# A change to a kernel

A Trainium2 kernel in Tile for eight cores. Each change is traced through the code before it is run; then its result is given, and at the end why.

## The inputs

From the reference program:

~~~python
D_MODEL = 1024
BATCH = 1
SEQ = 256
DEPTH = 4
N_MIXERS = 3
PLE_DIM = 256
D_FF = 4 * D_MODEL
EPS = 1e-6
NEG_INF = -1e30
S5_GROUP = 16
S5_GROUPS = D_MODEL // S5_GROUP
S5_STATE = 64
S5_CHUNK = 128
FOX_HEADS = 16
FOX_HEAD_DIM = D_MODEL // FOX_HEADS
FOX_IN = 3 * D_MODEL + FOX_HEADS
Q_BLOCK = 128
GLA_HEADS = 4
GLA_KD = D_MODEL // 2
GLA_VD = D_MODEL
GLA_DK = GLA_KD // GLA_HEADS
GLA_DV = GLA_VD // GLA_HEADS
GLA_RANK = 16
GLA_GATE_NORM = 16.0
GLA_CHUNK = 64
GLA_IN = 2 * GLA_KD + 2 * GLA_VD + GLA_RANK
N_A = (DEPTH + 2) // 3
N_B = (DEPTH + 1) // 3
N_C = DEPTH // 3
kernel_name = "hybrid_s5_fox_gla_trunk"
~~~

The reference program's inputs, by name, type and shape, before any split over the cores:

~~~text
x: bfloat16 [1, 256, 1024]
p: bfloat16 [4, 1, 256, 256]
norm_mix: bfloat16 [4, 1024]
norm_mlp: bfloat16 [4, 1024]
norm_ple: bfloat16 [4, 1024]
s5_w_in: bfloat16 [2, 1024, 1024]
s5_lam_re: bfloat16 [2, 64, 64]
s5_lam_im: bfloat16 [2, 64, 64]
s5_log_dt: bfloat16 [2, 64]
s5_b_re: bfloat16 [2, 64, 64, 16]
s5_b_im: bfloat16 [2, 64, 64, 16]
s5_c_re: bfloat16 [2, 64, 16, 64]
s5_c_im: bfloat16 [2, 64, 16, 64]
s5_d: bfloat16 [2, 1024]
s5_w_glu: bfloat16 [2, 1024, 2048]
s5_w_out: bfloat16 [2, 1024, 1024]
fox_w_in: bfloat16 [1, 1024, 3088]
fox_b_f: bfloat16 [1, 16]
fox_w_out: bfloat16 [1, 1024, 1024]
gla_w_in: bfloat16 [1, 1024, 3088]
gla_w_g2: bfloat16 [1, 16, 512]
gla_b_g: bfloat16 [1, 512]
gla_norm: bfloat16 [1, 1024]
gla_w_out: bfloat16 [1, 1024, 1024]
mlp_w1: bfloat16 [4, 1024, 4096]
mlp_w2: bfloat16 [4, 4096, 1024]
ple_proj: bfloat16 [4, 256, 1024]
ple_gate: bfloat16 [4, 1024, 1024]
final_norm: bfloat16 [1024]
~~~

## The kernel

This version passes the check below. Parts that the changes do not touch are left out, as marked.

~~~python
import heapq
import math
import concourse.bass as bass
from concourse import mybir
BF = mybir.dt.bfloat16
F32 = mybir.dt.float32
HF = mybir.dt.float16
ACT = mybir.ActivationFunctionType
ALU = mybir.AluOpType
AX = mybir.AxisListType
ALL = ("core_a", "core_b", "hbm")
D = 1024
EPS = 1e-6
L = 4
NCH = 128 // L
MAGIC = 12582912.0
# ... lines 17 to 21 left out
PI_IN = 3.1415925
# ... lines 23 to 60 left out
WINDOW, WARM = 3.4, 3000
LAT = 0.16
TABLES = {ACT.Exp: (0,), ACT.Tanh: (0, 11), ACT.Gelu_apprx_tanh: (11,), ACT.Softplus: (24,), ACT.Sin: (30,)}
class Fut:
    def __init__(self):
        self.set, self.v = False, None
class Task:
    def __init__(self, gen, t, bias):
# ... lines 69 to 75 stand in the diff
        self.n = math.prod(sh[1:])
        self.f32 = name == "matmul" and ins[-1].dtype == F32
        self.held = name == "matmul" and not kw.get("stop", True)
        self.sbuf16 = all(str(x.dtype) != str(F32) for x in list(outs) + list(ins))
        self.scaled = not isinstance(kw.get("scale", 1.0), (int, float)) or kw.get("bias") is not None
# ... lines 81 to 101 left out
        self.K, self.eng, self.k = K, eng, key
# ... lines 103 to 111 left out
class Kernel:
    def __init__(self, tc, ins, outs, cp, wp, rp, sp, pp):
        self.tc, self.nc, self.ins, self.out = tc, tc.nc, ins, outs[0]
        self.cp, self.wp, self.rp, self.sp, self.pp_ = cp, wp, rp, sp, pp
        self.hres = [None, None]
        self.W, self.pieces, self.chain = {}, [], []
        self.now, self.link = 0.0, 0.0
        self.side, self.uses, self.slots = False, {}, {}
        self.gens, self.futs = [], {}
        self.slot, self.rot, self.wr, self.rd = {}, {}, {}, {}
        self.free = dict.fromkeys(("pe", "dve", "act", "pool"), 0.0)
        self.actset, self.last_pe = None, None
        self.cols, self.warming = [], False
        nc = tc.nc
        E = self.e = type("Engines", (), {})()
        E.tensor, E.vector = Engine(self, nc.tensor, "pe"), Engine(self, nc.vector, "dve")
        E.scalar, E.gpsimd, E.sync = Engine(self, nc.scalar, "act"), Engine(self, nc.gpsimd, "pool"), nc.sync
    def spawn(self, gen, dt=0.0, bias=0.0):
        self.gens.append(Task(gen, self.now + dt, bias))
        return self.gens[-1]
    def loop(self):
        while self.gens:
            best = None
            for i, t in enumerate(self.gens):
                r = self.start_of(t)
                if r is None:
                    continue
                sticky = 0 if t is self.last_pe and isinstance(t.op, Op) and t.op.eng == "pe" else 1
# ... lines 140 to 146 stand in the diff
            _, t, s = best
            self.now = max(self.now, s - t.bias) if t.bias else max(self.now, s)
            self.step(t, s)
# ... lines 150 to 172 left out
    def ready(self, op):
# ... lines 174 to 177 left out
        for k in op.wk:
            e, end = self.wr.get(k, (None, 0.0))
            if e != op.eng:
                r = max(r, end + LAT)
            for e, end in self.rd.get(k, {}).items():
                if e != op.eng:
                    r = max(r, end + LAT)
        return r
# ... lines 186 to 192 stand in the diff
        if op.name == "send":
            self.free[op.eng] = s + 0.1
            b = max(s + 0.6, self.link)
            self.link = b + op.wire
            end = b + op.wire + 0.35
        else:
            self.free[op.eng] = end
        for k in op.rk:
            d = self.rd.setdefault(k, {})
            d[op.eng] = max(d.get(op.eng, 0.0), end if op.name != "send" else s + 1.2)
        for k in op.wk:
# ... lines 204 to 214 stand in the diff
    def key(self, ap):
        n = ap.name if isinstance(ap.name, str) else ap.name()
        return self.slot.get(n, n)
    def seen(self, tile, t):
        self.wr[self.key(tile[:])] = ("dma", t)
    def fut(self, *key):
        if key not in self.futs:
            self.futs[key] = Fut()
        return self.futs[key]
    def set(self, f, v=None):
# ... lines 225 to 230 stand in the diff
        self.slot[t[:].name] = f"{tag}#{n % bufs}"
        return t
    def bank(self, h, shape, dt=F32):
        return self.slotted(self.pp_, shape, dt, f"A{h}", 2, f"bank{h}")
    def sbank(self, shape, dt=F32):
        return self.slotted(self.pp_, shape, dt, "S", 1, "sbank")
    def side_lock(self):
        while self.side:
            yield 0.3
        self.side = True
    def wk(self, name, shape, dt=HF, bufs=1, tag=None):
        return self.slotted(self.sp, shape, dt, tag or name, bufs, name)
    def plan_w(self, name, src, kt, cols, step, tag=None, bufs=1):
# ... lines 244 to 246 left out
    def plan(self, name, shape, parts, tag=None, bufs=1):
        cell = {}
        def piece(i, last):
            def go(force):
# ... lines 251 to 257 left out
                ks, sub, src = parts[i]
# ... lines 259 to 274 left out
    def feed(self, n=1000, force=False):
        for _ in range(n):
            if not self.pieces:
                return
            ins = self.pieces[0](force)
            if ins is None:
                return
            self.pieces.pop(0)
            after = self.chain[-NDEPTH] if len(self.chain) >= NDEPTH else self.anchor
            if after is not None:
                self.tc.add_manual_dep(ins.ins, after.ins.name, SYNC, reason="pace the loads")
            self.chain.append(ins)
    anchor, wt = None, 0.0
    def w(self, name):
        while name not in self.W:
# ... lines 290 to 296 left out
    def plan_weights(self):
        ins, nc = self.ins, self.nc
        pid = nc.sync.partition_id()
        own = bass.ds(pid * 128, 128)
        def glu(j, nm):
            src = ins["s5_w_glu"][j].rearrange("(k p) (z c) -> p k z c", p=128, z=2)
            self.plan("glu" + nm, [128, 8, 2, 128],
                      [(slice(k, k + 2), z, src[:, k:k + 2, z, own]) for z in (1, 0) for k in range(0, 8, 2)], tag="glu")
        def mlp(l):
            self.plan_w(f"w1_{l}", ins["mlp_w1"][l], 8, 512, 1, tag="w1", bufs=2)
            self.plan(f"w2_{l}", [128, 4, 1024], [
                (k, slice(n, n + 512), ins["mlp_w2"][l].rearrange("(k p) f -> p k f", p=128)[:, k, n:n + 512])
                for k in range(4) for n in (0, 512)], tag="w2", bufs=2)
            self.plan(f"p{l}", [128, 2, 256], [(None, None, ins["p"][l, 0].rearrange("(h t) f -> t h f", h=2))], tag="p", bufs=2)
            self.plan_w(f"proj{l}", ins["ple_proj"][l], 2, 128, 2, tag="proj", bufs=2)
            self.plan_w(f"gate{l}", ins["ple_gate"][l], 8, 128, 2, tag="gate", bufs=2)
        self.plan_w("s5in0", ins["s5_w_in"][0], 8, 128, 2, tag="s5in")
        glu(0, "0")
        self.plan_w("s5out0", ins["s5_w_out"][0], 8, 128, 2, tag="s5out")
        mlp(0)
        fw = ins["fox_w_in"][0].rearrange("(k p) c -> p k c", p=128)
        self.plan("foxf", [128, 8, 2], [(None, None, fw[:, :, bass.ds(pid * 2 + 3 * D, 2)])])
        fq = ins["fox_w_in"][0][:, 0:3 * D].rearrange("(k p) (s c) -> p k s c", p=128, s=3)
        self.plan("foxqkv", [128, 8, 3, 128], [(slice(k, k + 2), s, fq[:, k:k + 2, s, own]) for s in range(3) for k in range(0, 8, 2)])
        self.plan_w("foxout", ins["fox_w_out"][0], 8, 128, 2)
        mlp(1)
        gw = ins["gla_w_in"][0].rearrange("(k p) c -> p k c", p=128)
        hd = pid // 2
        self.plan("glag", [128, 8, 16], [(None, None, gw[:, :, 3072:3088])])
        self.plan("glag2", [16, 128], [(None, None, ins["gla_w_g2"][0])])
        offs = (hd * 128, hd * 128 + 512, pid * 128 + 2048)
        self.plan("glaqkr", [128, 8, 3, 128], [(slice(k, k + 2), s, gw[:, k:k + 2, bass.ds(o, 128)])
                                               for s, o in enumerate(offs) for k in range(0, 8, 2)])
        offs = (pid * 128 + 1024, hd * 512 - pid * 128 + (1024 + 128))
        self.plan("glav", [128, 8, 2, 128], [(slice(k, k + 2), s, gw[:, k:k + 2, bass.ds(o, 128)])
                                             for s, o in enumerate(offs) for k in range(0, 8, 2)])
        self.plan_w("glaout", ins["gla_w_out"][0], 8, 128, 2)
        mlp(2)
        self.plan_w("s5in3", ins["s5_w_in"][1], 8, 128, 2, tag="s5in")
        glu(1, "3")
        self.plan_w("s5out3", ins["s5_w_out"][1], 8, 128, 2, tag="s5out")
        mlp(3)
    def run(self):
# ... lines 340 to 370 stand in the diff
                sy.dma_start(out=vrB[4:8, :], in_=ins["norm_ple"][:, :])
                sy.dma_start(out=vrB[8:9, :], in_=ins["final_norm"].rearrange("(o f) -> o f", o=1))
# ... lines 373 to 378 stand in the diff
            g.memset(ones_f[:], 1.0)
            idf = self.idf = cp.tile([128, 128], F32, name="idf")
            g.affine_select(idf[:], ones_f[:], pattern=[[1, 128]], compare_op=ALU.is_equal, fill=0.0, base=0, channel_multiplier=-1)
            self.ident = cp.tile([128, 128], BF, name="ident")
            v.tensor_copy(out=self.ident[:], in_=idf[:])
            self.idh = cp.tile([128, 128], HF, name="idh")
# ... lines 385 to 387 left out
            self.fill = cp.tile([128, 512], BF, name="fill")
            v.memset(self.fill[:], 1.0)
            self.mhalf = cp.tile([128, 1], F32, name="mhalf")
            v.memset(self.mhalf[:], -0.5)
            self.io5 = cp.tile([128, 5], F32, name="io5")
            for k in range(5):
# ... lines 394 to 407 stand in the diff
            self.msem = self.ssem = 0
            outs = [t[:] for r in self.ring + self.sring for t in r]
            with self.tc.collective(replica_groups=[list(range(8))], shared_outs=outs, sems=NMAIN + NSMALL) as cc:
                self.cc = cc
                self.S5 = [None, None]
# ... lines 413 to 423 stand in the diff
        for l in range(4):
            for nm in ("mix", "mlp", "ple"):
                print("vt", h, nm, l, round(self.now, 1))
                if h == 0:
                    self.set(self.fut("start", nm, l))
                if nm == "mlp":
                    yield from self.mlp_layer(l, h)
                elif nm == "ple":
                    yield from self.ple_layer(l, h)
                elif l == 1:
                    yield from self.fox_layer(h)
                elif l == 2:
                    yield from self.gla_layer(h)
                else:
                    yield from self.s5_layer(l // 3, l, h)
    def send(self, h, src, small=False, a2a=False):
# ... lines 440 to 448 left out
        def go():
# ... lines 450 to 455 left out
            inc = cc.remote_dma_broadcast_einops(dst[:], src, remote_sem=sem, **pat)
# ... lines 457 to 461 left out
    def send_h(self, h, hg, sq_src, want):
        H = yield from self.send(h, hg[:])
        N = {k: Fut() for k in ("ms", "rc", "rs")}
        self.spawn(self.norm(h, sq_src, want, N))
        self.H[h], self.N[h] = H, N
    H, N = [None, None], [None, None]
    def norm(self, h, new, want, N):
        nc = self.e
        sq = self.wk(f"sq{h}", [128, 128], BF)
        yield nc.scalar.activation(out=sq[:], in_=new[:], func=ACT.Square)
        ps = self.R[h][0:1, 1, :]
        yield self.mm(ps, self.ones[:, 0:1], sq[:], True, True)
        row = self.wk(f"row{h}", [1, 128], F32)
        yield nc.scalar.copy(out=row[:], in_=ps)
        parts = yield from self.send(h, row[:], small=True)
        ps = self.R[h][:, 1, 0:1]
        yield self.mm(ps, parts[:], self.ones_f[:8, 0:1], True, True)
        ms = self.wk(f"ms{h}", [128, 1], F32, bufs=2)
        yield nc.vector.tensor_scalar(out=ms[:], in0=ps, scalar1=SC * SC / D, scalar2=EPS * SC * SC, op0=ALU.mult, op1=ALU.add)
        self.set(N["ms"], ms)
        if "rc" in want or "rs" in want:
# ... lines 483 to 485 left out
            if "rs" in want:
                ps = yield from self.row_of(h, rc)
                self.set(N["rs"], ps)
    def row_of(self, h, rc):
        ps = self.R[h][:, 0, :]
# ... lines 491 to 495 left out
        yield v.scalar_tensor_tensor(out=hg[:], in0=ps, scalar=g, in1=self.hpg[h][:], op0=ALU.mult, op1=ALU.add)
        new = self.wk(f"hres{h}", [128, 128], F32, bufs=2)
        yield v.tensor_tensor(out=new[:], in0=ps, in1=self.hres[h][:], op=ALU.add)
# ... lines 499 to 503 left out
        yield self.e.scalar.activation(out=t[:], in_=(hres or self.hres[h])[:], func=ACT.Copy, scale=g)
        self.hpg[h] = t
    def startup_x(self):
        nc, cp = self.e, self.cp
        v = nc.vector
        ps = self.bank(0, [128, 2, 128], BF)
        for h in range(2):
            yield nc.tensor.transpose(ps[:, h, :], self.xo[:, h, :], self.ident[:])
        vps = self.bank(1, [128, 6], BF)
        yield nc.tensor.transpose(vps[:], self.vrA[:], self.ident[:6, :6])
        self.vA = cp.tile([128, 6], F32, name="vA")
        yield v.tensor_copy(out=self.vA[:], in_=vps[:])
        self.vAs = cp.tile([128, 6], F32, name="vAs")
        yield v.tensor_scalar(out=self.vAs[:], in0=vps[:], scalar1=SC, scalar2=None, op0=ALU.mult)
        self.gmix = lambda l: self.vAs[:, l:l + 1]
        self.s5d = lambda j: self.vA[:, 4 + j:5 + j]
        for h in range(2):
            hr = self.wk(f"hres{h}", [128, 128], F32, bufs=2)
            yield nc.scalar.copy(out=hr[:], in_=ps[:, h, :])
            self.hres[h] = hr
            hg = self.wk(f"hg{h}", [128, 128], bufs=2)
            ins = yield v.tensor_scalar(out=hg[:], in0=ps[:, h, :], scalar1=self.gmix(0), scalar2=None, op0=ALU.mult)
            yield from self.send_h(h, hg, hr, ("rs",))
            self.set(self.fut("x", h))
        self.rest_of_loads(ins)
    def late_consts(self):
        nc, cp = self.e, self.cp
# ... lines 531 to 535 left out
        yield v.tensor_copy(out=self.vB[:], in_=vps[:])
        self.vBs = cp.tile([128, 11], F32, name="vBs")
        yield v.tensor_scalar(out=self.vBs[:], in0=vps[:], scalar1=SC, scalar2=None, op0=ALU.mult)
# ... lines 539 to 542 left out
        yield v.tensor_scalar(out=self.gnh[:], in0=self.vB[:, 9:10], scalar1=0.5, scalar2=None, op0=ALU.mult)
        self.fbf = cp.tile([2, 1], F32, name="fbf")
        yield v.tensor_copy(out=self.fbf[:], in_=self.fb[:])
        self.side = False
# ... lines 547 to 552 left out
        yield g.tensor_copy(out=self.cmask[:], in_=m[:])
# ... lines 554 to 570 left out
    def ple_pre(self, l):
# ... lines 572 to 579 left out
        yield nc.scalar.copy(out=pT[:], in_=tp[:])
        ps = self.sbank([128, 2, 128])
# ... lines 582 to 585 left out
        yield nc.scalar.activation(out=pp[:], in_=ps[:], func=ACT.Copy, scale=0.5)
        self.side = False
        self.used(f"p{l}", f"p{l}", f"proj{l}", f"proj{l}")
        self.set(self.fut("pp", l), pp)
    def s5_params(self):
        nc, cp = self.e, self.cp
# ... lines 592 to 608 stand in the diff
        b5 = lambda t: t[:].unsqueeze(2).to_broadcast([128, 8, 5])
        io = self.io5[:].unsqueeze(1).to_broadcast([128, 8, 5])
# ... lines 611 to 650 stand in the diff
        a1, a2, a3, a4 = (cs(f"ca{i}", [128, 8]) for i in range(4))
        yield v.scalar_tensor_tensor(out=a1[:], in0=er, scalar=1.0, in1=LD[:, 0], op0=ALU.subtract, op1=ALU.mult)
        yield tt(v, a2[:], ei, LD[:, 1], ALU.mult)
        yield tt(v, a3[:], ei, LD[:, 0], ALU.mult)
# ... lines 655 to 666 stand in the diff
            u = self.wk("zu", [128, 2, 4, 16], F32, tag=f"zu{j}")
            w = self.wk("zw", [128, 2, 4, 16], F32, tag=f"zw{j}")
            B = lambda p: self.Braw[:, p, j]
            yield tt(e, u[:, 0], B(0), cb(a1), ALU.mult)
            yield tt(e, u[:, 1], B(1), cb(a1), ALU.mult)
            yield tt(e, w[:, 0], B(1), cb(a3), ALU.mult)
# ... lines 673 to 719 stand in the diff
            xtp = self.sbank([128, 4, 2, 128], HF) if j else self.bank(0, [128, 4, 2, 128], HF)
            for i in range(4):
                for p in range(2):
# ... lines 723 to 745 stand in the diff
        H, N = self.H[h], self.N[h]
        w = self.w(f"s5in{l}")
        ups = self.bank(h, [128, 128])
        for k in range(8):
            ins = yield self.mm(ups[:], w[:, k, :], H[:, k, :], k == 0, k == 7)
# ... lines 751 to 758 stand in the diff
        yield v.tensor_tensor(out=u[:], in0=us[:], in1=rs, op=ALU.mult)
        for r in range(4):
            q = slice(32 * r, 32 * r + 32)
            if r < 2:
# ... lines 763 to 773 stand in the diff
        for t in range(L):
            yield self.mm(yv[:, :, t:L], d["KD"][:, t, :], uv[:, :, 0:L - t], t == 0, False)
        cs = slice(NCH * h, NCH * h + NCH)
# ... lines 777 to 783 stand in the diff
        yield v.tensor_tensor(out=P1[:], in0=P1[:], in1=P2[:], op=ALU.add)
        if h == 1:
            yield self.fut("scan", l)
            prevR, prevS = self.fut("scan", l).v
# ... lines 788 to 794 stand in the diff
        yield v.tensor_tensor(out=D2[:, 0], in0=R[:, 1], in1=tab[:, 2, :, cs], op=ALU.mult)
        yield v.tensor_tensor(out=D2[:, 1], in0=R[:, 0], in1=tab[:, 3, :, cs], op=ALU.mult)
        yield v.tensor_tensor(out=D1[:], in0=R[:], in1=cosb, op=ALU.mult)
        S = self.wk(f"sS{h}", [128, 2, 4, NCH + 1])
# ... lines 799 to 802 left out
        yield v.tensor_tensor(out=S[:, :, :, 1:NCH + 1], in0=D1[:], in1=D2[:], op=ALU.add)
# ... lines 804 to 811 left out
        yield nc.scalar.activation(out=vv[:], in_=yps[:], func=ACT.Gelu_apprx_tanh)
# ... lines 813 to 822 left out
        yield v.tensor_scalar(out=t[:], in0=t[:], scalar1=0.5, scalar2=0.5, op0=ALU.mult, op1=ALU.add)
        zz = self.wk(f"zz{h}", [128, 128])
        yield v.tensor_tensor(out=zz[:], in0=zps[:, 0, :], in1=t[:], op=ALU.mult)
# ... lines 826 to 836 left out
    def mlp_layer(self, l, h):
        nc = self.e
        v = nc.vector
        H, N = self.H[h], self.N[h]
        if h == 0:
            self.spawn(self.ple_pre(l), 0.5, 0.3)
        w1, w2 = self.w(f"w1_{l}"), self.w(f"w2_{l}")
        a = self.wk(f"act{h}", [128, 4, 128])
        downs = [None, None]
        ups = [None, None]
        for m2 in range(2):
            ups[m2] = self.bank(h, [128, 2, 128])
# ... lines 849 to 855 stand in the diff
            yield v.tensor_tensor(out=a[:, 2 * m2:2 * m2 + 2, :], in0=r[:], in1=r[:], op=ALU.mult)
        for n in range(2):
            downs[n] = self.bank(h, [128, 4, 128])
# ... lines 859 to 872 stand in the diff
        ps = self.bank(h, [128, 128])
        for k in range(8):
            ins = yield self.mm(ps[:], R[:, k, :], self.idh[:], k == 0, k == 7)
        yield from self.residual(h, ps[:], self.gple(l), ("rs",))
    def ple_layer(self, l, h):
        nc = self.e
        v, g = nc.vector, nc.gpsimd
        H, N = self.H[h], self.N[h]
# ... lines 881 to 884 left out
        yield v.tensor_tensor(out=hpre[:], in0=self.hres[h][:], in1=pp, op=ALU.add)
        yield from self.pre_gain(h, gn, hpre)
        w = self.w(f"gate{l}")
        ps = self.bank(h, [128, 128])
# ... lines 889 to 892 left out
        yield nc.scalar.copy(out=gs[:], in_=ps[:])
        yield N["rs"]
        yield v.tensor_tensor(out=gs[:], in0=gs[:], in1=N["rs"].v, op=ALU.mult)
        t = self.wk(f"th{h}", [128, 128], F32)
        yield nc.scalar.activation(out=t[:], in_=gs[:], func=ACT.Tanh, scale=0.5)
        yield v.tensor_tensor(out=t[:], in0=t[:], in1=pp, op=ALU.mult)
        hg = self.wk(f"hg{h}", [128, 128], bufs=2)
        yield v.scalar_tensor_tensor(out=hg[:], in0=t[:], scalar=gn, in1=self.hpg[h][:], op0=ALU.mult, op1=ALU.add)
        new = self.wk(f"hres{h}", [128, 128], F32, bufs=2)
        yield v.tensor_tensor(out=new[:], in0=t[:], in1=hpre[:], op=ALU.add)
# ... lines 903 to 909 left out
        yield v.tensor_copy(out=ht[:], in_=tp[:])
        yield from self.send_h(h, ht, new, ("rc",))
        H, N = self.H[h], self.N[h]
# ... lines 913 to 915 left out
        yield v.tensor_scalar(out=o[:, 0:4, :], in0=H[:, 0:4, :], scalar1=rc[:], scalar2=None, op0=ALU.mult)
        yield nc.scalar.activation(out=o[:, 4:8, :], in_=H[:, 4:8, :], func=ACT.Copy, scale=rc[:])
        nc.sync.dma_start(out=self.out[0, h * 128:(h + 1) * 128, 0:512], in_=o[:, 0:4, :].rearrange("p a b -> p (a b)"))
        yield nc.scalar.dma_start(out=self.out[0, h * 128:(h + 1) * 128, 512:1024], in_=o[:, 4:8, :].rearrange("p a b -> p (a b)"))
    def fox_layer(self, h):
        nc, cp = self.e, self.cp
        v = nc.vector
        H, N = self.H[h], self.N[h]
# ... lines 924 to 927 left out
        kT, vt, F = self.fk, self.fv, self.fF
# ... lines 929 to 940 left out
        yield nc.scalar.copy(out=qs[:], in_=qk[:, 0:2, :])
        fs = self.wk(f"ffs{h}", [2, 128], F32)
        yield nc.scalar.copy(out=fs[:], in_=fps[0:2, :])
# ... lines 944 to 946 left out
        yield v.tensor_tensor(out=z[:], in0=fs[:], in1=rs[0:2, :], op=ALU.mult)
        yield v.tensor_scalar(out=z[:], in0=z[:], scalar1=self.fbf[:], scalar2=None, op0=ALU.add)
        e = self.wk(f"fe{h}", [2, 128], F32)
        yield nc.scalar.activation(out=e[:], in_=z[:], func=ACT.Softplus, scale=-1.0)
# ... lines 951 to 954 left out
        yield v.tensor_tensor(out=kT[:, tk], in0=qs[:, 1, :], in1=rs, op=ALU.mult)
        yield nc.scalar.activation(out=vt[:, h, :], in_=qk[:, 2, :], func=ACT.Copy, scale=rc[:])
# ... lines 957 to 966 left out
        yield v.tensor_tensor_scan(out=F[:, tk], data0=self.ones_f[0:2, :], data1=e[:],
                             initial=(0.0 if h == 0 else F[:, 127:128]), op0=ALU.mult, op1=ALU.add)
# ... lines 969 to 977 left out
        P = self.wk(f"fP{h}", [128, 2, 256])
# ... lines 979 to 981 left out
        yield v.reciprocal(out=ri[:], in_=sm[:])
# ... lines 983 to 989 left out
        yield nc.scalar.copy(out=PT[:, 0, 0:h + 1], in_=tp[:, 0, 0:h + 1])
        yield v.tensor_copy(out=PT[:, 1, 0:h + 1], in_=tp[:, 1, 0:h + 1])
# ... lines 992 to 997 left out
        yield v.tensor_copy(out=ob[:], in_=ops[:])
        X = yield from self.send(h, ob[:])
        yield from self.out_proj(h, "foxout", X, 1)
    def gla_layer(self, h):
        nc = self.e
        v, g = nc.vector, nc.gpsimd
        H, N = self.H[h], self.N[h]
# ... lines 1005 to 1009 left out
        yield nc.scalar.copy(out=gs[:], in_=gps[0:16, :])
# ... lines 1011 to 1015 left out
        yield nc.scalar.copy(out=qs[:], in_=qkr[:])
# ... lines 1017 to 1019 left out
        yield v.tensor_tensor(out=gl[:], in0=gs[:], in1=rs[0:16, :], op=ALU.mult)
        rsb = rs.unsqueeze(1).to_broadcast([128, 3, 128])
        yield v.tensor_tensor(out=qs[:], in0=qs[:], in1=rsb, op=ALU.mult)
# ... lines 1023 to 1029 left out
        yield v.tensor_scalar(out=z[:], in0=g2[:], scalar1=self.glab, scalar2=None, op0=ALU.add)
        yield nc.scalar.activation(out=z[:], in_=z[:], func=ACT.Softplus, scale=-1.0)
        bc = self.wk(f"gbc{h}", [128, 128], F32)
        yield v.tensor_tensor_scan(out=bc[:], data0=self.greset[:], data1=z[:], initial=0.0, op0=ALU.mult, op1=ALU.add)
# ... lines 1034 to 1103 left out
~~~

## The check

Each version is built for the chip and then run in the instruction-level simulator with its race detector on. The run must end, and the outputs must be finite and agree with the reference within bounds. A version can fail by a data race, a semaphore race, a deadlock, NaN or inf, wrong values, a read of memory that it has not written, or a refusal by the build. The simulator fills memory that was never written with NaN and refuses most reads of bytes that still belong to an earlier tile. Tile gives a tile its slot at its first write; tiles of one tag take their slots in the order in which the code first writes them, while other ready work may be reordered; a deadlock over slots is found when the kernel is built.

## Change 1, to the kernel above

~~~diff
--- before.py
+++ after.py
@@ -69,7 +69,7 @@
         self.gen, self.t, self.bias, self.op, self.begun = gen, t, bias, 0.0, False
 class Op:
     def __init__(self, K, eng, name, fn, outs, ins, kw):
-        self.eng, self.name, self.fn, self.kw = eng, name, fn, kw
+        self.eng, self.name, self.fn, self.kw, self.cls = eng, name, fn, kw, 1
         self.wk = [K.key(o) for o in outs]
         self.rk = [K.key(i) for i in ins]
         sh = (ins if name in ("tensor_reduce",) else outs)[0].shape
@@ -140,7 +140,7 @@
                 if sticky == 0 and r[0] <= self.free["pe"]:
                     key = (min(r[0], self.now), -1, 0, i)
                 else:
-                    key = (r[0] + t.bias, 0, r[1], i)
+                    key = (r[0] + t.bias, getattr(t.op, "cls", 1), r[1], i)
                 if best is None or key < best[0]:
                     best = (key, t, r[0])
             assert best is not None, "every generator waits"
@@ -186,7 +186,7 @@
     def issue(self, op, s):
         if op.eng == "pe":
             if s - self.free["pe"] > 0.5 and self.warming:
-                self.warm(0.6 * (s - self.free["pe"]))
+                self.warm(0.55 * (s - self.free["pe"]))
             self.cols = [c for c in self.cols if c[0] > s - 2 * WINDOW]
             self.cols.append((s, op.n))
         end = s + op.cost(self)
@@ -204,11 +204,10 @@
             self.wr[k] = (op.eng if op.name != "send" else "link", end)
         return op.fn()
     def pe_rate(self):
-        return 0.00045 if sum(c for t, c in self.cols if t > self.now - WINDOW) >= WARM else 0.00085
+        return 0.00052 if sum(c for t, c in self.cols if t > self.now - WINDOW) >= WARM else 0.00085
     def warm(self, gap):
-        n = 0
-        while gap > 0.3 + 0.25 * n and n < 8:
-            n += 1
+        c = sum(c for t, c in self.cols if t > self.now - WINDOW)
+        n = max(0, min(int(gap / (512 * self.pe_rate())), math.ceil((1.3 * WARM - c) / 512)))
         for _ in range(n):
             self.nc.tensor.matmul(self.spare[:], self.fill[:, 0:128], self.fill[:], start=True, stop=True, skip_group_check=True)
         self.cols.append((self.now, 512 * n))
@@ -225,6 +224,10 @@
         f.set, f.v = True, v
     def mm(self, out, lhsT, rhs, start, stop):
         return self.e.tensor.matmul(out, lhsT, rhs, start=start, stop=stop, skip_group_check=True)
+    def mm_low(self, *a):
+        op = self.mm(*a)
+        op.cls = 2
+        return op
     def slotted(self, pool, shape, dt, tag, bufs, name):
         t = pool.tile(shape, dt, tag=tag, bufs=bufs, name=name)
         n = self.rot[tag] = self.rot.get(tag, -1) + 1
@@ -340,31 +343,35 @@
         nc, cp, ins = self.nc, self.cp, self.ins
         sy, ac, g, v = nc.sync, nc.scalar, nc.gpsimd, nc.vector
         with self.tc.manual_schedule():
-            self.praw = cp.tile([128, 3, 2, 4], BF, name="praw")
-            sy.dma_start(out=self.praw[:, 0], in_=ins["s5_lam_re"].rearrange("j (r a) n -> (a n) j r", a=2))
-            dt = ins["s5_log_dt"].rearrange("j (r a) -> a j r", a=2)
-            for a in range(2):
-                ac.dma_start(out=self.praw[64 * a:64 * a + 64, 2], in_=dt[a:a + 1].to_broadcast([64, 2, 4]))
-            sy.dma_start(out=self.praw[:, 1], in_=ins["s5_lam_im"].rearrange("j (r a) n -> (a n) j r", a=2))
+            self.plam = cp.tile([128, 2, 2, 4], BF, name="plam")
+            self.pdt = cp.tile([128, 2, 4], BF, name="pdt")
             self.xo = cp.tile([128, 2, 128], BF, name="xo")
-            sy.dma_start(out=self.xo[:], in_=ins["x"][0].rearrange("(h t) f -> t h f", h=2))
             vrA = cp.tile([6, 128], BF, name="vrA")
             self.Braw = cp.tile([128, 2, 2, 4, 16], BF, name="Braw")
             self.Craw = cp.tile([128, 2, 2, 64], BF, name="Craw")
+            dt = ins["s5_log_dt"].rearrange("j (r a) -> a j r", a=2)
+            for a, e in enumerate((sy, ac)):
+                e.dma_start(out=self.pdt[64 * a:64 * a + 64], in_=dt[a:a + 1].to_broadcast([64, 2, 4]))
+            ac.dma_start(out=self.xo[:], in_=ins["x"][0].rearrange("(h t) f -> t h f", h=2))
+            for k, nm in enumerate(("s5_lam_re", "s5_lam_im")):
+                sy.dma_start(out=self.plam[:, k], in_=ins[nm].rearrange("j (r a) n -> (a n) j r", a=2))
+            self.plan_weights()
+            sy.dma_start(out=vrA[0:4, :], in_=ins["norm_mix"][:, :])
+            ac.dma_start(out=vrA[4:6, :], in_=ins["s5_d"][:, :])
+            self.feed(4)
             for pi, nm in enumerate(("s5_b_re", "s5_b_im")):
                 ac.dma_start(out=self.Braw[:, pi, 0], in_=ins[nm][0].rearrange("(r a) n c -> (a n) r c", a=2))
-            sy.dma_start(out=vrA[0:4, :], in_=ins["norm_mix"][:, :])
-            sy.dma_start(out=vrA[4:6, :], in_=ins["s5_d"][:, :])
             for pi, nm in enumerate(("s5_c_re", "s5_c_im")):
-                sy.dma_start(out=self.Craw[:, pi], in_=ins[nm].rearrange("j g c n -> (g c) j n"))
-            self.plan_weights()
-            self.feed(4)
+                ac.dma_start(out=self.Craw[:, pi], in_=ins[nm].rearrange("j g c n -> (g c) j n"))
+            for t, at in ((self.plam, 4.4), (self.pdt, 3.5), (self.xo, 4.2), (vrA, 4.8), (self.Braw, 8.0), (self.Craw, 9.0)):
+                self.seen(t, at)
+            self.seen(self.W["s5in0"], 8.0)
             vrB = cp.tile([11, 128], BF, name="vrB")
             fb = cp.tile([2, 1], BF, name="fb")
             self.vrA, self.vrB, self.fb = vrA, vrB, fb
             def rest(after):
                 self.anchor = after
-                self.feed(6)
+                self.feed(4)
                 for pi, nm in enumerate(("s5_b_re", "s5_b_im")):
                     sy.dma_start(out=self.Braw[:, pi, 1], in_=ins[nm][1].rearrange("(r a) n c -> (a n) r c", a=2))
                 sy.dma_start(out=vrB[0:4, :], in_=ins["norm_mlp"][:, :])
@@ -373,6 +380,8 @@
                 sy.dma_start(out=vrB[9:10, :], in_=ins["gla_norm"][:, :])
                 sy.dma_start(out=vrB[10:11, :], in_=ins["gla_b_g"][:, :])
                 sy.dma_start(out=fb[:], in_=ins["fox_b_f"].rearrange("o f -> f o"))
+                self.seen(vrB, self.now + 10.0)
+                self.seen(fb, self.now + 10.0)
                 self.feed()
             self.rest_of_loads = rest
             ones_f = self.ones_f = cp.tile([128, 128], F32, name="ones_f")
@@ -394,14 +403,24 @@
                 v.memset(self.io5[:, k:k + 1], float(k))
             self.ioc = cp.tile([128, 64], F32, name="ioc")
             g.iota(self.ioc[:], pattern=[[4, 64]], base=0, channel_multiplier=0, allow_small_or_imprecise_dtypes=True)
-            self.XB = cp.tile([128, 4, 2, 4, 2, 16], HF, name="XB")
-            g.memset(self.XB[:], 0.0)
+            junk = cp.tile([128, 1], F32, name="junk")
+            nc.scalar.activation(out=junk[:], in_=self.mhalf[:], func=ACT.Exp)
+            self.actset = 0
             self.CA = []
             for j in range(2):
                 t = cp.tile([128, 2, 5, 4, 2, 16], HF, name=f"CA{j}")
-                if j == 0:
-                    g.memset(t[:], 0.0)
+                (v if j == 0 else g).memset(t[:], 0.0)
                 self.CA.append(t)
+            self.U4 = []
+            for h in range(2):
+                t = cp.tile([128, 4, 128], HF, name=f"U4_{h}")
+                v.memset(t[:], 0.0)
+                self.U4.append(t)
+            self.XB = cp.tile([128, 4, 2, 4, 2, 16], HF, name="XB")
+            g.memset(self.XB[:], 0.0)
+            bm = self.bm = cp.tile([128, 4, 2, 16], F32, name="bmask")
+            g.affine_select(bm[:], ones_f[:].rearrange("p (r a c) -> p r a c", r=4, a=2), pattern=[[-32, 4], [-16, 2], [0, 16]], compare_op=ALU.is_ge, fill=0.0, base=0, channel_multiplier=1)
+            g.affine_select(bm[:], bm[:], pattern=[[32, 4], [16, 2], [0, 16]], compare_op=ALU.is_ge, fill=0.0, base=15, channel_multiplier=-1)
             self.ring = [[self.rp.tile([128, 8, 128], HF, name=f"rb{h}{i}") for i in range(NRING)] for h in range(2)]
             self.sring = [[self.rp.tile([8, 128], F32, name=f"sb{h}{i}") for i in range(NRING)] for h in range(2)]
             self.nx, self.ns = [0, 0], [0, 0]
@@ -413,11 +432,11 @@
                 self.spare = self.pp_.tile([128, 512], F32, name="spare")
                 self.warming = True
                 self.R = [self.pp_.tile([128, 4, 128], F32, name=f"rows{h}") for h in range(2)]
-                self.spawn(self.startup_x(), 4.6)
-                self.s5task = self.spawn(self.s5_params(), 3.5)
+                self.spawn(self.startup_x())
+                self.s5task = self.spawn(self.s5_params())
                 self.spawn(self.late_consts(), 10.0, 0.5)
                 for h in range(2):
-                    self.spawn(self.half(h), 4.0)
+                    self.spawn(self.half(h))
                 self.loop()
     def half(self, h):
         yield self.fut("x", h)
@@ -592,17 +611,13 @@
         v, g, ac = nc.vector, nc.gpsimd, nc.scalar
         cs = lambda nm, sh, dt=F32: cp.tile(sh, dt, name=nm)
         tt = lambda e, o, a, b, op: e.tensor_tensor(out=o, in0=a, in1=b, op=op)
-        raw = self.praw[:].rearrange("p k j r -> p k (j r)")
+        rdt = self.pdt[:].rearrange("p j r -> p (j r)")
+        rl = self.plam[:].rearrange("p k j r -> p k (j r)")
         dt = cs("s5dt", [128, 8])
-        yield ac.activation(out=dt[:], in_=raw[:, 2], func=ACT.Exp)
+        yield ac.activation(out=dt[:], in_=rdt, func=ACT.Exp)
         P = cs("s5P", [128, 2, 8])
-        yield v.tensor_copy(out=P[:], in_=raw[:, 0:2])
+        yield v.tensor_copy(out=P[:], in_=rl)
         lr, li = P[:, 0, :], P[:, 1, :]
-        sqs, den, LD = cs("c_sq", [128, 2, 8]), cs("c_den", [128, 8]), cs("c_ld", [128, 2, 8])
-        yield tt(v, sqs[:], P[:], P[:], ALU.mult)
-        yield tt(v, den[:], sqs[:, 0], sqs[:, 1], ALU.add)
-        yield v.reciprocal(out=den[:], in_=den[:])
-        yield tt(v, LD[:], P[:], den[:].unsqueeze(1).to_broadcast([128, 2, 8]), ALU.mult)
         lrdt, t0 = cs("lrdt", [128, 8]), cs("t0", [128, 8])
         yield tt(v, lrdt[:], lr, dt[:], ALU.mult)
         yield v.scalar_tensor_tensor(out=t0[:], in0=li, scalar=1.0 / TWO_PI, in1=dt[:], op0=ALU.mult, op1=ALU.mult)
@@ -611,40 +626,19 @@
         mg = cs("mg", [128, 8, 5])
         yield tt(v, mg[:], b5(lrdt), io, ALU.mult)
         yield ac.activation(out=mg[:], in_=mg[:], func=ACT.Exp)
-        def reduce(e, F, R):
-            yield e.tensor_scalar(out=R, in0=F, scalar1=MAGIC, scalar2=MAGIC, op0=ALU.add, op1=ALU.subtract)
-            yield tt(e, F, F, R, ALU.subtract)
         F5, R5 = cs("F5", [128, 2, 8, 5]), cs("R5", [128, 2, 8, 5])
         yield tt(v, F5[:, 0], b5(t0), io, ALU.mult)
         yield v.tensor_scalar(out=F5[:, 1], in0=F5[:, 0], scalar1=0.25, scalar2=None, op0=ALU.add)
-        yield from reduce(v, F5[:], R5[:])
+        yield from self.reduce(v, F5[:], R5[:])
         yield ac.activation(out=R5[:], in_=F5[:], func=ACT.Sin, scale=2 * PI_IN)
-        f0, rnd = cs("f0", [128, 8]), cs("rnd", [128, 8])
-        yield v.tensor_copy(out=f0[:], in_=t0[:])
-        yield from reduce(v, f0[:], rnd[:])
-        self.tabs, Fs = [], []
-        for j in range(2):
-            e = v if j == 0 else g
-            jr = slice(4 * j, 4 * j + 4)
-            F, R = cs(f"Ft{j}", [128, 2, 4, 64]), self.wk("Rt", [128, 2, 4, 64], F32) if j == 0 else None
-            yield tt(e, F[:, 0], f0[:, jr].unsqueeze(2).to_broadcast([128, 4, 64]),
-               self.ioc[:].unsqueeze(1).to_broadcast([128, 4, 64]), ALU.mult)
-            yield e.tensor_scalar(out=F[:, 1], in0=F[:, 0], scalar1=0.25, scalar2=None, op0=ALU.add)
-            if j == 0:
-                yield from reduce(e, F[:], R[:])
-            Fs.append((F, R))
-            self.tabs.append(cs(f"tab{j}", [128, 4, 4, 64]))
-        yield from self.side_lock()
-        ctp = self.sbank([128, 2, 2, 128], BF)
-        for p in range(2):
-            for j in range(2):
-                c2 = self.wk(f"c2{p}{j}", [128, 2, 64], BF, tag="c2", bufs=4)
-                yield ac.copy(out=c2[:], in_=self.Craw[:, p, j].unsqueeze(1).to_broadcast([128, 2, 64]))
-                yield nc.tensor.transpose(ctp[:, p, j, :], c2[:].rearrange("q a n -> q (a n)"), self.ident[:])
-        yield ac.activation(out=self.tabs[0][:, 1], in_=Fs[0][0][:, 0], func=ACT.Sin, scale=2 * PI_IN)
-        yield ac.activation(out=self.tabs[0][:, 0], in_=Fs[0][0][:, 1], func=ACT.Sin, scale=2 * PI_IN)
-        yield ac.activation(out=self.tabs[0][:, 2], in_=Fs[0][0][:, 0], func=ACT.Sin, scale=-2 * PI_IN)
-        E = cs("s5E", [128, 2, 8, 5])
+        sqs, den, LD = cs("c_sq", [128, 2, 8]), cs("c_den", [128, 8]), cs("c_ld", [128, 2, 8])
+        yield tt(v, sqs[:], P[:], P[:], ALU.mult)
+        yield tt(v, den[:], sqs[:, 0], sqs[:, 1], ALU.add)
+        yield v.reciprocal(out=den[:], in_=den[:])
+        yield tt(v, LD[:], P[:], den[:].unsqueeze(1).to_broadcast([128, 2, 8]), ALU.mult)
+        Z = self.Z = cs("s5Z", [128, 2, 8, 32], HF)
+        self.spawn(self.s5_tables(t0, mg), 0.0, 0.3)
+        E, Eh = cs("s5E", [128, 2, 8, 5]), cs("s5Eh", [128, 2, 8, 5], HF)
         yield tt(v, E[:, 0], R5[:, 1], mg[:], ALU.mult)
         yield tt(v, E[:, 1], R5[:, 0], mg[:], ALU.mult)
         er, ei = E[:, 0, :, 1], E[:, 1, :, 1]
@@ -655,12 +649,7 @@
         yield v.scalar_tensor_tensor(out=a4[:], in0=er, scalar=1.0, in1=LD[:, 1], op0=ALU.subtract, op1=ALU.mult)
         yield tt(v, a1[:], a1[:], a2[:], ALU.add)
         yield tt(v, a3[:], a3[:], a4[:], ALU.subtract)
-        Z = cs("s5Z", [128, 2, 8, 32])
-        for p in range(2):
-            for a in range(2):
-                ps = slice(64 * a, 64 * a + 64)
-                src = ctp[ps, p].rearrange("q j (r a c) -> q (j r) a c", r=4, a=2)[:, :, a, :]
-                yield ac.activation(out=Z[ps, p, :, 16:32], in_=src, func=ACT.Copy, scale=(1.0 if p == 0 else -1.0))
+        yield ac.copy(out=Eh[:], in_=E[:])
         def bbar(e, j):
             jr = slice(4 * j, 4 * j + 4)
             cb = lambda t: t[:, jr].unsqueeze(2).to_broadcast([128, 4, 16])
@@ -673,47 +662,37 @@
             yield tt(e, w[:, 1], B(0), cb(a3), ALU.mult)
             yield tt(e, Z[:, 0, jr, 0:16], u[:, 0], w[:, 0], ALU.subtract)
             yield tt(e, Z[:, 1, jr, 0:16], u[:, 1], w[:, 1], ALU.add)
+        def powers(j, part, n):
+            jr, c = slice(4 * j, 4 * j + 4), slice(16 * part, 16 * part + 16)
+            sh = [128, n, 4, 16]
+            T = [self.wk(f"s5T{i}", sh, HF, tag=f"T{i}{part}") for i in range(4)]
+            Eb = lambda p: Eh[:, p, jr, 0:n].rearrange("q r k -> q k r").unsqueeze(3).to_broadcast(sh)
+            Zb = lambda p: Z[:, p, jr, c].unsqueeze(1).to_broadcast(sh)
+            for i, (a, b) in enumerate(((0, 0), (1, 1), (0, 1), (1, 0))):
+                yield tt(g if (i == 3 and part and j == 0) else v, T[i][:], Eb(a), Zb(b), ALU.mult)
+            return T
         yield from bbar(v, 0)
-        self.side = False
-        bm = cs("bmask", [128, 4, 2, 16])
         for j in range(2):
             if j == 1:
                 self.s5task.bias = 0.5
-                F, R = Fs[1][0], self.wk("Rt", [128, 2, 4, 64], F32)
+                yield self.fut("tabs")
+                F, R = self.F1, self.wk("Rt", [128, 2, 4, 64], F32)
                 yield self.fut("start", "mlp", 0)
-                yield g.memset(self.CA[1][:], 0.0)
                 yield v.tensor_scalar(out=R[:], in0=F[:], scalar1=MAGIC, scalar2=MAGIC, op0=ALU.add, op1=ALU.subtract)
                 yield tt(v, F[:], F[:], R[:], ALU.subtract)
                 yield from bbar(v, 1)
                 yield self.fut("start", "mlp", 1)
-                for k, sl, sg in ((1, 0, 1), (0, 1, 1), (2, 0, -1)):
+                for k, sl, sg in ((1, 0, 1), (0, 1, 1), (2, 0, -1), (3, 0, 1)):
                     yield ac.activation(out=self.tabs[1][:, k], in_=F[:, sl], func=ACT.Sin, scale=sg * 2 * PI_IN)
             jr = slice(4 * j, 4 * j + 4)
             XB, CA = self.XB, self.CA[j]
-            sh = [128, 5, 4, 32]
-            T = [self.wk(f"s5T{i}", sh, F32, tag=f"T{i}") for i in range(4)]
-            Eb = lambda p: E[:, p, jr, :].rearrange("q r k -> q k r").unsqueeze(3).to_broadcast(sh)
-            Zb = lambda p: Z[:, p, jr, :].unsqueeze(1).to_broadcast(sh)
-            for i, (a, b) in enumerate(((0, 0), (1, 1), (0, 1), (1, 0))):
-                yield tt(g if (i == 3 and j == 0) else v, T[i][:], Eb(a), Zb(b), ALU.mult)
-            for a in range(2):
-                ps = slice(64 * a, 64 * a + 64)
-                if j == 1 and a == 0:
-                    yield self.fut("start", "mlp", 2)
-                e = v
-                yield tt(e, XB[ps, :, 0, :, a, :], T[0][ps, 0:4, :, 0:16], T[1][ps, 0:4, :, 0:16], ALU.subtract)
-                yield tt(v if j else g, CA[ps, 0, :, :, a, :], T[0][ps, :, :, 16:32], T[1][ps, :, :, 16:32], ALU.add)
-                yield tt(e, XB[ps, :, 1, :, a, :], T[2][ps, 0:4, :, 0:16], T[3][ps, 0:4, :, 0:16], ALU.add)
-                yield tt(v, CA[ps, 1, :, :, a, :], T[2][ps, :, :, 16:32], T[3][ps, :, :, 16:32], ALU.subtract)
-            if j == 0:
-                yield g.memset(bm[:], 1.0)
-                yield g.affine_select(bm[:], bm[:], pattern=[[-32, 4], [-16, 2], [0, 16]], compare_op=ALU.is_ge, fill=0.0, base=0, channel_multiplier=1)
-                yield g.affine_select(bm[:], bm[:], pattern=[[32, 4], [16, 2], [0, 16]], compare_op=ALU.is_ge, fill=0.0, base=15, channel_multiplier=-1)
-                self.U4 = []
-                for h in range(2):
-                    t = cs(f"U4_{h}", [128, 4, 128], HF)
-                    yield g.memset(t[:], 0.0)
-                    self.U4.append(t)
+            halves = [slice(64 * a, 64 * a + 64) for a in range(2)]
+            T = yield from powers(j, 0, 4)
+            if j == 1:
+                yield self.fut("start", "mlp", 2)
+            for a, ps in enumerate(halves):
+                yield tt(v, XB[ps, :, 0, :, a, :], T[0][ps], T[1][ps], ALU.subtract)
+                yield tt(v, XB[ps, :, 1, :, a, :], T[2][ps], T[3][ps], ALU.add)
             XT = cs(f"XT{j}", [128, 4, 2, 128], HF)
             if j == 1:
                 yield from self.side_lock()
@@ -723,23 +702,84 @@
                     yield nc.tensor.transpose(xtp[:, i, p, :], XB[:, i, p].rearrange("q r a c -> q (r a c)"), self.idh[:])
             if j == 1:
                 yield ac.copy(out=XT[:], in_=xtp[:])
+                self.side = False
+            else:
+                yield ac.copy(out=XT[:, 0:2], in_=xtp[:, 0:2])
+                yield v.tensor_copy(out=XT[:, 2:4], in_=xtp[:, 2:4])
+            self.S5[j] = dict(XT=XT, mag=mg[:, jr, 4], tab=self.tabs[j])
+            self.set(self.fut("s5x", j))
+            if j == 0:
+                yield self.fut("tabs")
+                yield self.fut("cpart")
+            T = yield from powers(j, 1, 5)
+            for a, ps in enumerate(halves):
+                yield tt(v if j else g, CA[ps, 0, :, :, a, :], T[0][ps], T[1][ps], ALU.add)
+                yield tt(v, CA[ps, 1, :, :, a, :], T[2][ps], T[3][ps], ALU.subtract)
+            if j == 1:
+                yield from self.side_lock()
             kp = self.sbank([128, 4, 128]) if j else self.bank(1, [128, 4, 128])
             for p in range(2):
                 yield self.mm(kp[:].rearrange("q t c -> q (t c)"), XB[:, 0, p].rearrange("q r a c -> q (r a c)"),
-                        CA[:, p, 0:4].rearrange("q k r a c -> q (k r a c)"), p == 0, p == 1)
-            if j == 0:
-                yield ac.copy(out=XT[:], in_=xtp[:])
+                              CA[:, p, 0:4].rearrange("q k r a c -> q (k r a c)"), p == 0, p == 1)
             KD = cs(f"KD{j}", [128, 4, 128], HF)
-            yield tt(v, KD[:], kp[:], bm[:].rearrange("q r a c -> q (r a c)").unsqueeze(1).to_broadcast([128, 4, 128]), ALU.mult)
+            yield tt(v, KD[:], kp[:], self.bm[:].rearrange("q r a c -> q (r a c)").unsqueeze(1).to_broadcast([128, 4, 128]), ALU.mult)
             yield v.scalar_tensor_tensor(out=KD[:, 0, :], in0=self.ident[:], scalar=self.s5d(j), in1=KD[:, 0, :], op0=ALU.mult, op1=ALU.add)
             if j == 1:
                 self.side = False
-            M0 = cs(f"M0{j}", [128, 2, 4, NCH])
-            yield g.tensor_copy(out=M0[:], in_=mg[:, jr, 4:5].unsqueeze(1).to_broadcast([128, 2, 4, NCH]))
-            yield g.memset(M0[:, :, :, 0:1], 0.0)
-            yield ac.copy(out=self.tabs[j][:, 3], in_=self.tabs[j][:, 1])
-            self.S5[j] = dict(KD=KD, XT=XT, CA=CA, M0=M0, mag=mg[:, jr, 4], tab=self.tabs[j])
-            self.set(self.fut("s5", j), None)
+                M0 = self.M0[1]
+                yield g.tensor_copy(out=M0[:], in_=mg[:, jr, 4:5].unsqueeze(1).to_broadcast([128, 2, 4, NCH]))
+                yield g.memset(M0[:, :, :, 0:1], 0.0)
+            self.S5[j].update(KD=KD, CA=CA, M0=self.M0[j])
+            self.set(self.fut("s5", j))
+    def reduce(self, e, F, R):
+        yield e.tensor_scalar(out=R, in0=F, scalar1=MAGIC, scalar2=MAGIC, op0=ALU.add, op1=ALU.subtract)
+        yield e.tensor_tensor(out=F, in0=F, in1=R, op=ALU.subtract)
+    def s5_cpart(self):
+        nc = self.e
+        yield from self.side_lock()
+        ctp = self.sbank([128, 2, 2, 128], BF)
+        for p in range(2):
+            for j in range(2):
+                c2 = self.wk(f"c2{p}{j}", [128, 2, 64], BF, tag="c2", bufs=4)
+                yield nc.scalar.copy(out=c2[:], in_=self.Craw[:, p, j].unsqueeze(1).to_broadcast([128, 2, 64]))
+                yield nc.tensor.transpose(ctp[:, p, j, :], c2[:].rearrange("q a n -> q (a n)"), self.ident[:])
+        for p in range(2):
+            for a in range(2):
+                ps = slice(64 * a, 64 * a + 64)
+                src = ctp[ps, p].rearrange("q j (r a c) -> q (j r) a c", r=4, a=2)[:, :, a, :]
+                yield nc.scalar.activation(out=self.Z[ps, p, :, 16:32], in_=src, func=ACT.Copy, scale=(1.0 if p == 0 else -1.0))
+        self.side = False
+        self.set(self.fut("cpart"))
+    def s5_tables(self, t0, mg):
+        nc, cp = self.e, self.cp
+        v, g, ac = nc.vector, nc.gpsimd, nc.scalar
+        cs = lambda nm, sh, dt=F32: cp.tile(sh, dt, name=nm)
+        f0, rnd = cs("f0", [128, 8]), cs("rnd", [128, 8])
+        yield v.tensor_copy(out=f0[:], in_=t0[:])
+        yield from self.reduce(v, f0[:], rnd[:])
+        self.M0 = [cs(f"M0{j}", [128, 2, 4, NCH]) for j in range(2)]
+        self.tabs, Fs = [], []
+        for j in range(2):
+            jr = slice(4 * j, 4 * j + 4)
+            e = g
+            F = cs(f"Ft{j}", [128, 2, 4, 64])
+            yield e.tensor_tensor(out=F[:, 0], in0=f0[:, jr].unsqueeze(2).to_broadcast([128, 4, 64]),
+                                  in1=self.ioc[:].unsqueeze(1).to_broadcast([128, 4, 64]), op=ALU.mult)
+            yield e.tensor_scalar(out=F[:, 1], in0=F[:, 0], scalar1=0.25, scalar2=None, op0=ALU.add)
+            if j == 0:
+                R = self.wk("Rt", [128, 2, 4, 64], F32)
+                yield from self.reduce(v, F[:], R[:])
+            Fs.append(F)
+            self.tabs.append(cs(f"tab{j}", [128, 4, 4, 64], HF))
+            if j == 0:
+                for k, sl, sg in ((1, 0, 1), (0, 1, 1), (2, 0, -1), (3, 0, 1)):
+                    yield ac.activation(out=self.tabs[0][:, k], in_=F[:, sl], func=ACT.Sin, scale=sg * 2 * PI_IN)
+                self.F1 = None
+                self.spawn(self.s5_cpart(), 0.0, 0.1)
+                yield g.tensor_copy(out=self.M0[0][:], in_=mg[:, 0:4, 4:5].unsqueeze(1).to_broadcast([128, 2, 4, NCH]))
+                yield g.memset(self.M0[0][:, :, :, 0:1], 0.0)
+        self.F1 = Fs[1]
+        self.set(self.fut("tabs"))
     def s5_layer(self, j, l, h):
         nc = self.e
         v, g = nc.vector, nc.gpsimd
@@ -751,8 +791,6 @@
         self.used(f"s5in{l}")
         us = self.wk(f"us{h}", [128, 128], F32)
         yield nc.scalar.copy(out=us[:], in_=ups[:])
-        yield self.fut("s5", j)
-        d = self.S5[j]
         yield N["rs"]
         rs = N["rs"].v
         U4, u = self.U4[h], self.wk(f"u{h}", [128, 128])
@@ -763,11 +801,14 @@
                 yield nc.scalar.copy(out=U4[q, r, :], in_=u[q, :])
             else:
                 yield v.tensor_copy(out=U4[q, r, :], in_=u[q, :])
+        yield self.fut("s5x", j)
+        d = self.S5[j]
         inc = self.bank(h, [128, 2, 4, NCH])
         U4v = U4[:].rearrange("p r (c i) -> p r c i", i=L)
         for p in range(2):
             for i in range(L):
                 yield self.mm(inc[:, p], d["XT"][:, L - 1 - i, p, :], U4v[:, :, :, i], i == 0, i == L - 1)
+        yield self.fut("s5", j)
         yps = self.bank(h, [128, 128])
         yv = yps[:].rearrange("p (c j) -> p c j", j=L)
         uv = u[:].rearrange("p (c j) -> p c j", j=L)
@@ -777,7 +818,7 @@
         tab = d["tab"]
         sh = [128, 2, 4, NCH]
         cosb = tab[:, 0, :, cs].unsqueeze(1).to_broadcast(sh)
-        P1, P2 = self.wk(f"sP1{h}", sh, F32), self.wk(f"sP2{h}", sh, F32)
+        P1, P2 = self.wk(f"sP1{h}", sh), self.wk(f"sP2{h}", sh)
         yield v.tensor_tensor(out=P1[:], in0=inc[:], in1=cosb, op=ALU.mult)
         yield v.tensor_tensor(out=P2[:, 0], in0=inc[:, 1], in1=tab[:, 1, :, cs], op=ALU.mult)
         yield v.tensor_tensor(out=P2[:, 1], in0=inc[:, 0], in1=tab[:, 2, :, cs], op=ALU.mult)
@@ -788,7 +829,7 @@
             cy = self.wk("s5cy", [128, 2, 4], F32)
             yield v.tensor_tensor(out=cy[:], in0=prevR[:, :, :, NCH - 1], in1=d["mag"].unsqueeze(1).to_broadcast([128, 2, 4]), op=ALU.mult)
             yield v.tensor_tensor(out=P1[:, :, :, 0], in0=P1[:, :, :, 0], in1=cy[:], op=ALU.add)
-        R = self.wk(f"sR{h}", sh, F32)
+        R = self.wk(f"sR{h}", sh)
         fl = lambda t: t[:].rearrange("p a r c -> p (a r c)")
         yield v.tensor_tensor_scan(out=fl(R), data0=fl(d["M0"]), data1=fl(P1), initial=0.0, op0=ALU.mult, op1=ALU.add)
         D1, D2 = P1, P2
@@ -849,7 +890,7 @@
             for m in range(2):
                 mt = 2 * m2 + m
                 for k in range(8):
-                    ins = yield self.mm(ups[m2][:, m, :], w1[:, k, mt * 128:(mt + 1) * 128], H[:, k, :], k == 0, k == 7)
+                    ins = yield self.mm_low(ups[m2][:, m, :], w1[:, k, mt * 128:(mt + 1) * 128], H[:, k, :], k == 0, k == 7)
         for m2 in range(2):
             r = self.wk(f"relu{h}", [128, 2, 128], bufs=2)
             yield nc.scalar.activation(out=r[:], in_=ups[m2][:], func=ACT.Relu)
@@ -859,14 +900,13 @@
         for ks in ((0, 1), (2, 3)):
             for n in range(2):
                 for k in ks:
-                    ins = yield self.mm(downs[n][:].rearrange("p a b -> p (a b)"), a[:, k, :], w2[:, k, n * 512:(n + 1) * 512], k == 0, k == 3)
+                    ins = yield self.mm_low(downs[n][:].rearrange("p a b -> p (a b)"), a[:, k, :], w2[:, k, n * 512:(n + 1) * 512], k == 0, k == 3)
         yield N["ms"]
         rs2 = self.wk(f"rs2{h}", [128, 1], F32)
         yield v.reciprocal(out=rs2[:], in_=N["ms"].v[:])
         pt = self.wk(f"part{h}", [128, 8, 128])
-        for n in range(2):
-            yield nc.scalar.activation(out=pt[:, 4 * n:4 * n + 2, :], in_=downs[n][:, 0:2, :], func=ACT.Copy, scale=rs2[:])
-            yield v.tensor_scalar(out=pt[:, 4 * n + 2:4 * n + 4, :], in0=downs[n][:, 2:4, :], scalar1=rs2[:], scalar2=None, op0=ALU.mult)
+        yield nc.scalar.activation(out=pt[:, 0:4, :], in_=downs[0][:], func=ACT.Copy, scale=rs2[:])
+        yield v.tensor_scalar(out=pt[:, 4:8, :], in0=downs[1][:], scalar1=rs2[:], scalar2=None, op0=ALU.mult)
         self.used(f"w1_{l}", f"w2_{l}")
         yield from self.pre_gain(h, self.gple(l))
         R = yield from self.send(h, pt[:], a2a=True)
~~~

### Trace

1. Inventory of the diff.
- `Op.cls`, the `loop` key and `mm_low` change emission priority. `warm` and `pe_rate` change how many filler matmuls write `spare`.
- Setup: `praw` becomes `plam` and `pdt`. DMA queues are reshuffled, `seen` notes are added, and `rest` feeds 4 pieces instead of 6.
- Setup memsets of `CA[0]`, `CA[1]`, `U4` and `XB`, the mask `bm`, and a `junk` Exp.
- Spawn delays are removed.
- `s5_params` is split into itself, `s5_tables` and `s5_cpart`, with futures "tabs", "cpart" and "s5x". `Z`, `T`, `tabs` become fp16, `Eh` is new, and T tags become `T{i}{part}`.
- `s5_layer` waits on "s5x" before `inc` and on "s5" before `yps`. `P1`, `P2`, `R` become fp16.
- `mlp_layer`: `mm_low`, and one evacuation per `downs` bank.

2. Priority. `op = self.mm(*a)` returns the `Op`, because `e.tensor` is the wrapping `Engine`. A float or `Fut` gets class 1 through `getattr(t.op, "cls", 1)`. All keys stay 4-tuples, and the sticky key keeps -1. A generator's own order is unchanged, so the `k == 0` start still precedes `k == 7` in each group.

3. `warm`. With gap 1.1 and cold rate 0.00085, `int(1.1/0.435)` is 2. With c = 0 the cap is ceil(3900/512) = 8, and with c = 4000 the cap is 0. Every filler is `start=True` into `spare`, which has its own bank, and only PE writes it. TensorE matmuls complete in program order, so no hazard is added.

4. Parameter loads. Each `pdt` DMA fills 64 partitions with [64, 2, 4], for a = 0 and 1, so all 128 are written. `plam[:, k]` gets [128, 2, 4] for k = 0, 1. The views `rdt` [128, 8] and `rl` [128, 2, 8] match `dt` and `P`. No remaining printed line reads `praw`. `vrA` rows 0:4 and 4:6 cover all six. `Braw[:, :, 1]` still comes in `rest` and is read by `bbar(v, 1)`, after "start mlp 0".

5. Does `self.W["s5in0"]` exist at `seen`? The plan has kt = 8 in steps of 2, four pieces, all first in the list, and `self.feed(4)` precedes the lookup. The line that enters a tile into `W` is left out. `w()` loops until the name is there, which fits registration by the pieces. `seen` changes only the timing model.

6. New setup operands. `bm` selects from `ones_f` viewed as 4x2x16 = 128 columns. `ones_f` is memset earlier, and the two selects keep the old patterns, so the block mask is the same. GpSimd touches only SBUF here. `junk` reads `mhalf`, memset above it. `U4` is two 1 KiB zeroed tiles, and `s5_layer` fills only the diagonal blocks, so the other blocks remain zero. `CA[1]` now has its memset before `powers(1, 1, 5)` writes it, which covers the removed one.

7. `s5_tables`. For j = 0, `F[:, 0]` and `F[:, 1]` are formed on GpSimd and reduced on VectorE through `Rt`. Four Sin calls then fill k = 1, 0, 2, 3. Old `tab[3]` was a copy of `tab[1]` = sin(F0), and the tuple `(3, 0, 1)` gives the same. For j = 1, F stays unreduced until `s5_params` subtracts R after "start mlp 0", and its Sin comes after "start mlp 1". `M0[0]` takes `mg[:, 0:4, 4:5]` and zeroes column 0, as before; `M0[1]` is written in the `j == 1` branch before "s5" is set.

8. Is `self.tabs[0]` there when `self.S5[j] = dict(... tab=self.tabs[j])` runs? That line comes before `yield self.fut("tabs")`. `s5_tables` needs three small VectorE ops, two GpSimd ops and two VectorE ops of 512 elements before its append. After the spawn, `s5_params` needs E, the a-terms, `Eh`, and a `bbar` held by `self.seen(t, at)` with 8.0 for `Braw`. Four products, four XB ops, eight transposes and two copies follow. The loop picks by start time plus bias 0.3. Their append likely falls before the dict is built. This is order by schedule and not by a future. For j = 1 the tabs future has been awaited.

9. `powers`. Part 0, n = 4: `Eh[:, p, jr, 0:4]` becomes [128, 4, 4, 16], and `T[0][ps]` is [64, 4, 4, 16], matching `XB[ps, :, 0, :, a, :]`. Part 1, n = 5, matches `CA[ps, 0, :, :, a, :]` at [64, 5, 4, 16]. Both inputs start at partition 0 or both at 64, so no quadrant mismatch arises. Writers of Z: columns 0:16 by `bbar(v, 0)`, columns 16:32 for both j by `s5_cpart`, awaited by `yield self.fut("cpart")`. Signs of T0-T1, T2+T3, T0+T1, T2-T3 are unchanged. T, Z and tabs shrink; the other additions are small.

10. Side lock. `s5_cpart` takes it, uses `sbank`, and releases after the last `ctp` read is emitted. It waits on no future inside. For j = 1 the lock is taken for `xtp`, released after the copy, taken again for `kp`, and released after KD. "start mlp 2" is awaited before the lock. "cpart" is set by a task spawned before "tabs" is set, so no circle of futures forms. "s5x" for layer 3 is set after "start mlp 2", which precedes layer 3.

11. Banks. Tags A0, A1 have two slots each, S one, `spare` one, `rows` two: eight. Does the early `inc` strand A1? A possible order is `vps`, `ups`, `inc`, `kp`, `yps`. At `kp`, `ups` has been read by the `us` copy, so `inc` and `kp` hold the two slots. `inc` is not read until P1, after "s5". "s5" is set only after both KD operations are emitted, so `kp` has its last reader before `yps` is written. Slots come from a free pool, so `yps` takes `kp`'s slot. If `kp` goes first, it is free likewise. The `n % bufs` in `slotted` only names keys for the timing model. On A0, `ps` of startup ends long before `xtp`, and `inc` plus `yps` fit in two.

12. PSUM access. XT for j = 0 is read from one bank by ScalarE and VectorE. The Trainium skill page on PSUM says two engines in one bank and quadrant collide, reads included. Tile orders any same-bank pair within a tensor, so they are serialized. The new `downs` evacuation gives each engine its own bank: `pt[:, 0:4]` and `pt[:, 4:8]` cover all 8.

13. fp16 scan. `P1` feeds `tensor_tensor_scan` with fp32 `M0` and an fp16 `R`. The Trainium skill page on the Vector engine says compute is FP32 internally, so the rounding is on input and output. R is a rotated state of the size of S, which was already HF, so range is no new concern; rounding near 2^-11 is of the order already in XT, CA and S. The carry `cy` reads R column 31 in fp16 into F32, again one rounding. Whether the builder objects to an fp16 scan output is not shown; the operand is a plain elementwise stream, not a reduced output.

14. `s5_layer` for `inc`: `XT` is complete at "s5x" (both halves emitted), and Tile's dependencies order PE behind both copies. `d` is the same dict that `update` later extends, so `d["KD"]`, `CA` and `M0` exist after "s5".

15. Weighing. No certain fault was found. The residual risks are the fp16 scan output, the read of `self.tabs[0]` before its future, and A1 slot order. The riskiest new access is the early `inc` beside `kp` and `yps`, closed by `yield self.fut("s5", j)` standing before `yps = self.bank(h, [128, 128])`. The forecast is that the version passes.

Verdict before the run: it passes the check (chance of passing: 82 in 100).

### Result

The version passed the check.

## Why change 1 passed

A near version read memory that it had not written, or went out of bounds:

~~~text
concourse.bass_interp.WorkerFailure: Worker process crashed during simulation: 1 (exit code 1), 2 (exit code 1), 3 (exit code 1), 4 (exit code 1), 5 (exit code 1), 6 (exit code 1), 7 (exit code 1), 8 (exit code 1)
Worker 1 raised RuntimeError: Attempt to read data for sbuf tensor s5Z_378 (id: 82) accessed memory that's uninitialized
(The other workers' errors are in this exception's `raised`, and on stderr.)
~~~

From that version to this one:

~~~diff
--- before.py
+++ after.py
@@ -711,4 +711,5 @@
             if j == 0:
                 yield self.fut("tabs")
+                yield self.fut("cpart")
             T = yield from powers(j, 1, 5)
             for a, ps in enumerate(halves):
@@ -749,4 +750,5 @@
                 yield nc.scalar.activation(out=self.Z[ps, p, :, 16:32], in_=src, func=ACT.Copy, scale=(1.0 if p == 0 else -1.0))
         self.side = False
+        self.set(self.fut("cpart"))
     def s5_tables(self, t0, mg):
         nc, cp = self.e, self.cp
~~~

The easiest place to break is `Z`, filled by two generators: `bbar` writes columns 0:16, and the separately spawned `s5_cpart` writes columns 16:32. The j = 0 pass reads the second half in `yield from powers(j, 1, 5)`.

"tabs" does not cover that read. `s5_tables` only spawns `s5_cpart` and later sets "tabs". `s5_cpart` must still take `side_lock`, copy `Craw` (modelled at 9.0), transpose it and copy it into `self.Z[ps, p, :, 16:32]`. The generators emit in the order that `loop` picks. A dependency runs only from an access to accesses already emitted, so a read emitted first gets no wait on the later write.

`yield self.fut("cpart")` keeps it right. The future is set after the last write of `Z` in `s5_cpart`, so all four writes are emitted before the product, and Tile orders the engines from there.

The near version differs only in lacking that wait and its `set`, and stopped with `s5Z_378` "accessed memory that's uninitialized". The message names only the tensor. The pair follows from the two added lines: the wait stands directly before `powers(0, 1, 5)`, whose `T` products read columns 16:32 of `Z`, and its future is set directly after the `Z` copies of `s5_cpart`. The old code was protected because one generator wrote both halves of `Z` before its products. The deciding rule comes from the code and the message.

On a chip. No chip run of this version is shown, and a pass in the simulator leaves that open.

The trace in hindsight. The forecast was right. Step 9 decided it: it named both writers of `Z` and quoted `yield self.fut("cpart")` as covering columns 16:32. One detail of step 6 is false: `powers(1, 1, 5)` does not write `CA[1]`. It writes only the `T` tiles, and the add and subtract after it write `CA[1]`; the memset in the setup still precedes them, so the conclusion stands. Step 9 also left out `bbar(v, 1)`, which writes columns 0:16 of the j = 1 rows of `Z` in the same generator that reads them. Step 15 named the early `inc` as the riskiest access, whereas the near run shows that the `Z` read depends on the "cpart" wait. Step 5 rested on the left-out line that enters a tile into `W`. Step 8 rested on estimated times for `self.tabs[0]`, with no future behind them. The pass settles for this build that the append came first, that the slots on A1 closed, and that the builder accepts the fp16 scan output. The numerical doubt is settled only within the check's bounds.

To carry over. When one generator's writes to a shared tile are moved into a separately spawned generator, check that every reader yields on a future set after the last write is emitted; a future set by the task that merely spawns the writer does not cover it.
